# A change to a kernel

A Trainium2 kernel in Tile. Each change is traced through the code before it is run; then its result is given, and at the end why.

## The inputs

From the reference program:

~~~python
D_MODEL = 1024
BATCH = 1
SEQ = 512
DEPTH = 2
CHUNK = 64
N_MIXERS = 2
N_SB_LAYERS = (DEPTH + 1) // 2
N_RG_LAYERS = DEPTH // 2
SB_HEADS = 16
SB_HEAD_DIM = D_MODEL // SB_HEADS
Q_BLOCK = 128
RG_WIDTH = D_MODEL
RG_BLOCKS = 16
RG_BLOCK_DIM = RG_WIDTH // RG_BLOCKS
RG_CONV = 4
RG_C = 8.0
D_FF = 4 * D_MODEL
EPS = 1e-6
kernel_name = 'hybrid_stickbreak_rglru_encoder'
_drawn_inputs = setup_inputs
def setup_inputs(seed: int = 0) -> dict:
    key = jax.random.key(seed)
    ks = jax.random.split(key, 20)
    f32 = jnp.float32
    res_scale = (2.0 * DEPTH) ** -0.5
    x = jax.random.normal(ks[0], (BATCH, SEQ, D_MODEL), f32)
    norm_mix = 1.0 + 0.02 * jax.random.normal(ks[1], (DEPTH, D_MODEL), f32)
    norm_mlp = 1.0 + 0.02 * jax.random.normal(ks[2], (DEPTH, D_MODEL), f32)
    mlp_w1 = jax.random.normal(ks[3], (DEPTH, D_MODEL, D_FF), f32) * D_MODEL ** -0.5
    mlp_w2 = jax.random.normal(ks[4], (DEPTH, D_FF, D_MODEL), f32) * (D_FF ** -0.5 * res_scale)
    sb_w_qkv = jax.random.normal(ks[5], (N_SB_LAYERS, D_MODEL, 3 * D_MODEL), f32) * D_MODEL ** -0.5
    sb_w_o = jax.random.normal(ks[6], (N_SB_LAYERS, D_MODEL, D_MODEL), f32) * (D_MODEL ** -0.5 * res_scale)
    rg_w_in = jax.random.normal(ks[7], (N_RG_LAYERS, D_MODEL, 2 * RG_WIDTH), f32) * D_MODEL ** -0.5
    rg_conv_w = jax.random.normal(ks[8], (N_RG_LAYERS, RG_CONV, RG_WIDTH), f32) * RG_CONV ** -0.5
    rg_conv_b = 0.01 * jax.random.normal(ks[9], (N_RG_LAYERS, RG_WIDTH), f32)
    rg_w_a = jax.random.normal(ks[10], (N_RG_LAYERS, RG_BLOCKS, RG_BLOCK_DIM, RG_BLOCK_DIM), f32) * RG_BLOCK_DIM ** -0.5
    rg_b_a = 0.01 * jax.random.normal(ks[11], (N_RG_LAYERS, RG_WIDTH), f32)
    rg_w_x = jax.random.normal(ks[12], (N_RG_LAYERS, RG_BLOCKS, RG_BLOCK_DIM, RG_BLOCK_DIM), f32) * RG_BLOCK_DIM ** -0.5
    rg_b_x = 0.01 * jax.random.normal(ks[13], (N_RG_LAYERS, RG_WIDTH), f32)
    u = jax.random.uniform(ks[14], (N_RG_LAYERS, RG_WIDTH), f32, 0.9, 0.999)
    s = u ** (1.0 / RG_C)
    rg_lambda = jnp.log(s) - jnp.log1p(-s)
    rg_w_o = jax.random.normal(ks[15], (N_RG_LAYERS, RG_WIDTH, D_MODEL), f32) * (RG_WIDTH ** -0.5 * res_scale)
    norm_final = 1.0 + 0.02 * jax.random.normal(ks[16], (D_MODEL,), f32)
    return {'x': x, 'norm_mix': norm_mix, 'norm_mlp': norm_mlp, 'mlp_w1': mlp_w1, 'mlp_w2': mlp_w2,
            'sb_w_qkv': sb_w_qkv, 'sb_w_o': sb_w_o, 'rg_w_in': rg_w_in, 'rg_conv_w': rg_conv_w,
            'rg_conv_b': rg_conv_b, 'rg_w_a': rg_w_a, 'rg_b_a': rg_b_a, 'rg_w_x': rg_w_x,
            'rg_b_x': rg_b_x, 'rg_lambda': rg_lambda, 'rg_w_o': rg_w_o, 'norm_final': norm_final}
def setup_inputs(seed=0):
    import zlib
    import numpy as np
    out = dict(_drawn_inputs(seed))
    spreads = {}
    factors = {'norm_mix': 4.687,
     'norm_mlp': 3.514,
     'rg_conv_b': 13.136,
     'rg_b_a': 64.0,
     'rg_b_x': 51.19,
     'norm_final': 8.1}
    for name, (base, spread) in spreads.items():
        noise = np.random.default_rng([zlib.crc32(name.encode()), seed]).standard_normal(out[name].shape)
        drawn = base * np.exp(spread * noise) if base else spread * noise
        out[name] = __import__('jax').numpy.asarray(drawn.astype(out[name].dtype))
    for name, factor in factors.items():
        out[name] = (out[name] * factor).astype(out[name].dtype)
    return out
~~~

## The kernel

This version passes the check below. Parts that the changes do not touch are left out, as marked.

~~~python
from contextlib import ExitStack, nullcontext
from itertools import chain, count, islice
import numpy as np
import concourse.bass as bass
import concourse.tile as tile
from concourse import mybir
from concourse.masks import make_identity
from concourse._compat import with_exitstack
F32 = mybir.dt.float32
F32R = mybir.dt.float32r
AF = mybir.ActivationFunctionType
ALU = mybir.AluOpType
PSUM = bass.MemoryType.PSUM
P = 128
S = 512
D = 1024
C = D // P
DFF = 4096
H = 16
HD = 64
EPS = 1e-6
RG_C = 8.0
SCALE = HD ** -0.5
START = [
# ... lines 25 to 28 left out
FIRST = [(0, 0), (0, 1), (1, 0), (1, 1), *((i, k) for k in range(2, C) for i in range(2))]
WARM = 10
CUT = 2
PACE = 23.7
SCORE0, SCORES = 12, 19
VAL0, VALS = 35, 21
LESS = 4
SUMS = 4
BROAD = 8
EARLY = 5
# ... lines 39 to 54 left out
):
    nc = tc.nc
    V, A, G, PE = nc.vector, nc.scalar, nc.gpsimd, nc.tensor
    const = ctx.enter_context(tc.tile_pool(name="const", bufs=1))
    wpool = ctx.enter_context(tc.tile_pool(name="wpool", bufs=4))
    work = ctx.enter_context(tc.tile_pool(name="work", bufs=2))
    psum = ctx.enter_context(tc.tile_pool(name="psum", bufs=2, space=PSUM))
    TAGS = ("acc", "acc", "t", "t", "o", "o")
    turn = [0]
    def bank(tag=None):
        if tag is None:
            tag = TAGS[turn[0] % len(TAGS)]
            turn[0] += 1
        return psum.tile([P, S], F32, tag=tag, name=f"ps_{tag}")
    def f(ap):
        return ap.bitcast(F32)
    colt = const.tile([P, cols.shape[1]], F32, tag="colt", name="colt")
    def col(name):
        o, n = COLS[name]
        return colt[:, o : o + n]
    ones = const.tile([P, P], F32, tag="ones", name="ones")
    V.memset(ones, 1.0)
    ident = const.tile([P, P], F32, tag="ident", name="ident")
    make_identity(nc, ident)
    eps_t = const.tile([P, 1], F32, tag="eps", name="eps_t")
    V.memset(eps_t, EPS)
    A.activation(work.tile([P, 1], F32, tag="rt", name="early"), eps_t, AF.Sqrt)
    xgh = const.tile([P, C, S], F32R, tag="xgh", name="xgh")
    xgl = const.tile([P, C, S], F32R, tag="xgl", name="xgl")
    bh = const.tile([P, C, S], F32R, tag="bh", name="bh")
    bl = const.tile([P, C, S], F32R, tag="bl", name="bl")
    def halves(gname, c, xc):
        g = col(gname)[:, c : c + 1]
        A.activation(xgh[:, c, :], xc, AF.Identity, scale=g)
        return V.scalar_tensor_tensor(
            xgl[:, c, :], xc, g, f(xgh[:, c, :]), ALU.mult, ALU.subtract
        )
    def inv_rms(ps):
        r = work.tile([P, S], F32, tag="r", name="r")
        A.activation(r, ps, AF.Sqrt, bias=eps_t, scale=1.0 / D)
        V.reciprocal(r, r)
        return r
    class Squares:
        def __init__(self):
            self.acc = work.tile([P, S], F32, tag="ssq", name="ssq", bufs=1)
            self.begun = False
        def chunk(self, c, xc, last=None, pool=None):
            if not self.begun:
                self.begun = True
                A.activation(self.acc, xc, AF.Square)
            else:
                sq = (pool or work).tile([P, S], F32, tag="sq", name="sq")
                A.activation(sq, xc, AF.Square)
                if last is None:
                    G.tensor_tensor(self.acc, self.acc, sq, ALU.add)
                else:
                    with tc.issue_after(last.ins):
                        self.last = V.tensor_tensor(self.acc, self.acc, sq, ALU.add)
        def inv_rms(self):
            ps = bank("z")
            PE.matmul(ps, ones, self.acc, start=True, stop=True)
            return inv_rms(ps)
    def slab_parts(src, cuts):
        raw = wpool.tile([P, C, P], F32, tag="raw", name="raw", bufs=3)
        wh = wpool.tile([P, C, P], F32R, tag="wh", name="wh")
        wl = wpool.tile([P, C, P], F32R, tag="wl", name="wl")
        def fetch(i, queue=nc.sync):
            k = slice(*cuts[i : i + 2])
            queue.dma_start(out=raw[:, k, :], in_=src[:, k, :])
        def part(i):
            k = slice(*cuts[i : i + 2])
            A.copy(wh[:, k, :], raw[:, k, :])
            V.tensor_tensor(wl[:, k, :], raw[:, k, :], f(wh[:, k, :]), ALU.subtract)
        return wh, wl, fetch, part
    wpools, rawpools = [wpool], [wpool]
    slabs, loads = count(), count()
    adding, behind = [False], [None]
    def slab(src, cut=1, ks=range(C)):
        raws = rawpools[next(loads) % len(rawpools)]
        raw = raws.tile([P, C, P], F32, tag="raw", name="raw", bufs=3 if raws is wpool else 1)
        k = slice(ks.start, ks.stop)
        nc.sync.dma_start(out=raw[:, k, :], in_=src[:, k, :])
        pool = wpools[next(slabs) % len(wpools)]
        wh = pool.tile([P, C, P], F32R, tag="wh", name="wh")
        wl = pool.tile([P, C, P], F32R, tag="wl", name="wl")
        for i in range(cut):
            k = slice(ks.start + i * len(ks) // cut, ks.start + (i + 1) * len(ks) // cut)
            A.copy(wh[:, k, :], raw[:, k, :])
            if adding[0]:
                G.tensor_scalar(wl[:, k, :], f(wh[:, k, :]), -1.0, None, ALU.mult)
                G.dma_start(out=wl[:, k, :], in_=raw[:, k, :], accum_op=ALU.add)
            else:
                with tc.issue_after(behind[0]) if behind[0] else nullcontext():
                    V.tensor_tensor(wl[:, k, :], raw[:, k, :], f(wh[:, k, :]), ALU.subtract)
        return wh, wl
    def three(ps, ah, al, wh, wl, start, stop):
        PE.matmul(ps, wh, ah, start=start, stop=False)
        PE.matmul(ps, wl, ah, start=False, stop=False)
        PE.matmul(ps, wh, al, start=False, stop=stop)
    def dense(src, ah, al, tag=None, halves=None, ks=range(C), ps=None):
        wh, wl = halves or slab(src, ks=ks)
        ps = bank(tag) if ps is None else ps
        for k in ks:
            three(ps, ah[:, k, :], al[:, k, :], wh[:, k, :], wl[:, k, :], k == ks[0], k == ks[-1])
        return ps
    def beside(ws, ah, al, pss, at, ks=range(C)):
        for i, k in enumerate(ks):
            if i in at:
                at[i]()
            for ps, (wh, wl) in zip(pss, ws):
                three(ps, ah[:, k, :], al[:, k, :], wh[:, k, :], wl[:, k, :], i == 0, i == C - 1)
    ctx.enter_context(tc.manual_schedule(engines={mybir.EngineType.PE}))
    lams = {
        n: const.tile([P, C], F32, tag=f"lam_{n}", name=n)
        for n in ("ab", "pp", "den", "s1", "s2", "pl", "c8", "c4")
    }
    c8, c4 = lams["c8"], lams["c4"]
    def softplus():
        ab, pp, den, s1, s2, pl, _, _ = lams.values()
        lam = col("lam")
        V.tensor_scalar(ab, lam, -1.0, None, ALU.mult)
        V.tensor_tensor(ab, ab, lam, ALU.max)
        A.activation(pp, ab, AF.Sigmoid, scale=-1.0)
        yield
        V.tensor_scalar(den, pp, -1.0, 2.0, ALU.mult, ALU.add)
        V.reciprocal(den, den)
        V.tensor_tensor(s1, pp, den, ALU.mult)
        V.tensor_tensor(s2, s1, s1, ALU.mult)
        V.tensor_scalar(pl, s2, 1.0 / 17, 1.0 / 15, ALU.mult, ALU.add)
        for n in (13, 11, 9, 7, 5, 3, 1):
            V.tensor_tensor(pl, pl, s2, ALU.mult)
            V.tensor_scalar(pl, pl, 1.0 / n, None, ALU.add)
        V.tensor_tensor(pl, pl, s1, ALU.mult)
        V.tensor_scalar(den, lam, -1.0, 0.0, ALU.mult, ALU.max)
        V.scalar_tensor_tensor(c8, pl, 2.0, den, ALU.mult, ALU.add)
        V.tensor_scalar(c4, c8, RG_C * 0.5, None, ALU.mult)
        V.tensor_scalar(c8, c8, -RG_C, None, ALU.mult)
        yield
    soft = softplus()
    NB = S // P
    PAIRS = H // 2
    half = [slice(0, HD), slice(HD, P)]
    so, early = {}, {}
    home = ctx.enter_context(tc.tile_pool(name="home", bufs=1))
    HOMES = (*(("keep", 4),) * 4, *(("w3", 3),) * 3, ("osum", 1))
    def home_tile(tag, n, name):
        return home.tile([P, S], F32, tag=tag, name=name, bufs=n)
    with ExitStack() as actx:
        hp = actx.enter_context(tc.tile_pool(name="hp", bufs=2))
        sp = actx.enter_context(tc.tile_pool(name="sp", bufs=1))
        later = sp.tile([P, S], F32, tag="later", name="later")
# ... lines 206 to 211 left out
        for i in range(3):
            sc = sp.tile([P, S + 1], F32, tag=f"scan{i}", name=f"scan{i}")
            G.memset(sc[:, S : S + 1], 1.0)
            scans.append(sc)
        lasts = []
        for i in range(2):
            both = []
            for nm in ("h", "l"):
                t = sp.tile([P, 2 * P], F32R, tag=f"last{nm}{i}", name=f"last{nm}{i}")
                G.memset(f(t[:, :P]), 0.0)
                both.append(t)
            lasts.append(both)
        q, kh, kl, v, w = {}, {}, {}, {}, {}
        norm = {}
        def stacked(tag, parts):
            both = []
            for j in range(2):
                t = hp.tile([P, S], F32R, tag=f"{tag}{j}", name=f"{tag}{j}")
                for a, part in zip(half, parts):
                    nc.sync.dma_start(out=f(t[a, :]), in_=f(part[half[j], :]))
                both.append(t)
            return both
        def parted(x, tag):
            xh = hp.tile([P, S], F32R, tag=f"{tag}h", name=f"{tag}h", bufs=1)
            xl = hp.tile([P, S], F32R, tag=f"{tag}l", name=f"{tag}l", bufs=1)
            A.copy(xh, x)
            V.tensor_tensor(xl, x, f(xh), ALU.subtract)
            return xh, xl
        def q_halves(pair, ps):
            q[pair] = stacked("q", parted(ps, "x"))
        def first_halves(pq, pk):
            qh, ql = parted(pq, "x")
            h = hp.tile([P, S], F32R, tag="th", name="th", bufs=3)
            l = hp.tile([P, S], F32R, tag="tl", name="tl", bufs=3)
            A.copy(h, pk)
            V.tensor_tensor(l, pk, f(h), ALU.subtract)
            q[0], kh[0], kl[0] = [], [], []
            for j in range(2):
                for tag, two, to in (("q", (qh, ql), q), ("kh", (h, h), kh), ("kl", (l, l), kl)):
                    t = hp.tile([P, S], F32R, tag=f"{tag}{j}", name=f"{tag}{j}")
                    for a, part in zip(half, two):
                        nc.sync.dma_start(out=f(t[a, :]), in_=f(part[half[j], :]))
                    to[0].append(t)
        def k_halves(pair, ps):
            ks = hp.tile([P, S], F32, tag="ks", name="ks", bufs=1)
            V.tensor_tensor(ks, ps, norm["r"], ALU.mult)
            h, l = parted(ks, "x")
            kh[pair] = stacked("kh", (h, h))
            kl[pair] = stacked("kl", (l, l))
        def xg_step(ps, k, wh, wl):
            three(ps, xgh[:, k, :], xgl[:, k, :], wh[:, k, :], wl[:, k, :], k == 0, k == C - 1)
        def qk_steps(i, pair, then, halves=None, tag="acc"):
            if halves is None:
                behind[0] = lefts[-4].ins if len(lefts) > 3 else None
                with tc.issue_after(norm["copy"].ins):
                    halves = slab(w_qk[i, pair], CUT)
                behind[0] = None
            wh, wl = halves
            ps = bank(tag)
            for k in range(C):
                xg_step(ps, k, wh, wl)
                if k == C - 1:
                    then(pair, ps)
                yield
        warm = bank("z")
        for _ in range(WARM):
# ... lines 278 to 282 left out
        sums = work.tile([P, S], F32, tag="ssq", name="ssq", bufs=1)
        odd = hp.tile([P, S], F32, tag="ks", name="odd", bufs=1)
        sqs = [sums, odd, *(sc[:, :S] for sc in scans)]
        sqs += [work.tile([P, S], F32, tag=tag, name="sq") for tag in ("sq", "sq", "r")]
        others = {getattr(mybir.EngineType, e) for e in ("Activation", "DVE", "Pool", "SP")}
        with tc.manual_schedule(engines=others):
            for i in range(2):
                for j in range(2):
# ... lines 291 to 301 left out
            for kind, c in START:
                if kind == "x":
                    halves("mix0", c, xcs[c])
                elif kind != "s":
                    parts["qknm".index(kind)][3](c)
                else:
                    A.activation(sqs[c], xcs[c], AF.Square)
                    if c > 1:
                        e, acc = ((G, sums), (V, odd))[c % 2]
                        e.tensor_tensor(acc, acc, sqs[c], ALU.add)
            V.tensor_tensor(sums, sums, odd, ALU.add)
            for i, k in FIRST:
                xg_step(first[i], k, *parts[i][:2])
            first_halves(*first)
        def inverse():
# ... lines 317 to 322 left out
            rc, rp, rn = (work.tile([P, NB], F32, tag=n, name=n, bufs=1) for n in ("rc", "rp", "rn"))
            diag = work.tile([P, S], F32, tag="sq", name="diag")
            with tc.high_priority():
                norm["root"] = A.activation(rc, pc[:, :NB], AF.Sqrt, bias=eps_t, scale=1.0 / D)
                V.reciprocal(rc, rc)
# ... lines 328 to 336 left out
            r = work.tile([P, S], F32, tag="r", name="r")
# ... lines 338 to 341 left out
        def v_steps(m, tags=("acc",) * NB):
# ... lines 343 to 351 left out
            for t in range(NB):
                ts = slice(t * P, (t + 1) * P)
                ps = bank(tags[t])[:, : 2 * P]
                for k in range(C):
# ... lines 356 to 359 left out
                    if k == C - 1:
                        vt = hp.tile([P, 4, P], F32R, tag=f"v{t}", name=f"v{t}")
                        pv = ps.rearrange("p (h d) -> p h d", h=4)
                        rc = norm["rc"][:, t : t + 1]
                        A.activation(vt[:, :, :HD], pv, AF.Identity, scale=rc)
                        V.scalar_tensor_tensor(
                            vt[:, :, HD:], pv, rc, f(vt[:, :, :HD]), ALU.mult, ALU.subtract
                        )
                        v[m, t] = vt
                    if k % 2:
                        yield
        def so_part(c):
            wh, wl = slab(w_so[c], ks=range(EARLY))
            ps = bank("acc")
            for k in range(EARLY):
                three(ps, bh[:, k, :], bl[:, k, :], wh[:, k, :], wl[:, k, :], k == 0, k == EARLY - 1)
                if k == EARLY - 1:
                    early[c] = hp.tile([P, S], F32, tag="early", name="early")
                    A.copy(early[c], ps)
                yield
        def so_steps(c, tag):
            wh, wl = slab(w_so[c], CUT)
            ps = bank(tag)
            so[c] = ps, wh, wl
            for k in range(C - 2):
                three(ps, bh[:, k, :], bl[:, k, :], wh[:, k, :], wl[:, k, :], k == 0, False)
                yield
        def so_more(c, k):
            ps, wh, wl = so[c]
            three(ps, bh[:, k, :], bl[:, k, :], wh[:, k, :], wl[:, k, :], False, k == C - 1)
            yield
        def so_late(c, tag, k0):
            ps = bank(tag)
            so[c] = ps, *late[c]
            for k in range(k0, C - 1):
                wh, wl = late[c]
                three(ps, bh[:, k, :], bl[:, k, :], wh[:, k, :], wl[:, k, :], k == k0, False)
                yield
        class Spread:
            def __init__(self, tiles, k0):
                self.tiles = [t.rearrange("p (k f) -> p k f", f=P) for t in tiles]
                self.k0 = k0
            def __getitem__(self, at):
                k = at[1] - self.k0
                return self.tiles[k // 4][:, k % 4, :]
        def late_slab(c, k0, tags):
            raw = wpool.tile([P, C, P], F32, tag="raw", name="raw", bufs=3)
            nc.sync.dma_start(out=raw[:, k0:, :], in_=w_so[c][:, k0:, :])
            n = (C - k0 + 3) // 4
            tiles = [hp.tile([P, S], F32R, tag=t, name=t) for t in tags]
            for i in range(n):
                a, b = k0 + 4 * i, min(k0 + 4 * i + 4, C)
                h, l = (t[:, : (b - a) * P].rearrange("p (k f) -> p k f", f=P) for t in tiles[i::n])
                A.copy(h, raw[:, a:b, :])
                V.tensor_tensor(l, raw[:, a:b, :], f(h), ALU.subtract)
            late[c] = Spread(tiles[:n], k0), Spread(tiles[n:], k0)
        late = {}
        turns = [0]
        def score_steps(pair):
            for j in range(2):
                for qb in range(NB):
                    n = (qb + 1) * P
                    nn = max(n, 2 * P)
                    lhsT = q[pair][j][:, qb * P : n]
                    z = bank("z")
                    PE.matmul(z[:, :nn], lhsT, kh[pair][j][:, :nn], start=True, stop=False)
                    PE.matmul(z[:, :nn], lhsT, kl[pair][j][:, :nn], start=False, stop=True)
                    keep = home_tile("keep", 4, "keep")
                    pool = home if qb == NB - 1 else hp
                    wt = pool.tile([P, n], F32, tag=f"w{qb}", name=f"w{qb}", bufs=3)
                    if pair == 0:
                        V.tensor_tensor(keep[:, :n], z[:, :n], norm["r"][:, :n], ALU.mult)
                        z = keep
                    A.activation(wt, z[:, :n], AF.Sigmoid, scale=norm["rp"][:, qb : qb + 1])
                    A.activation(keep[:, :n], z[:, :n], AF.Sigmoid, scale=norm["rn"][:, qb : qb + 1])
                    t = wt[:, qb * P : n]
                    G.affine_select(
                        t, t, pattern=[[-1, P]], compare_op=ALU.is_gt,
                        fill=0.0, base=0, channel_multiplier=1,
                    )
                    sc = scans[turns[0] % 3]
                    turns[0] += 1
                    V.tensor_tensor_scan(
                        sc[:, S - n : S][:, ::-1], keep[:, :n][:, ::-1], later[:, S - n :][:, ::-1],
                        1.0, ALU.mult, ALU.max,
                    )
                    G.tensor_tensor(wt, wt, sc[:, S - n + 1 : S + 1], ALU.mult)
                    w[pair, j, qb] = wt
                    yield
        lows, lefts = [], []
        def low():
            pair, o = lows.pop()
            V.tensor_tensor(bl[:, pair, :], o, f(bh[:, pair, :]), ALU.subtract)
        def value_steps(pair):
            po, ready, left = {}, {}, {}
            o = None
            def turn(j, kb):
                n = S - kb * P
                tr = bank("t")
                for qb in range(kb, NB):
                    PE.transpose(
                        tr[:, (qb - kb) * P : (qb - kb + 1) * P],
                        w[pair, j, qb][:, kb * P : (kb + 1) * P], ident,
                    )
                if kb < NB - 1:
                    th = hp.tile([P, S], F32R, tag="th", name="th", bufs=3)
                    tl = hp.tile([P, S], F32R, tag="tl", name="tl", bufs=3)
                    dh, dl, q0 = th[:, :n], tl[:, :n], kb * P
                    ready[j, kb] = dh, dl, q0
                else:
                    mh, ml = lasts[j]
                    dh, dl, q0 = mh[:, P:], ml[:, P:], (kb - 1) * P
                    ready[j, kb] = mh, ml, q0
                with tc.high_priority():
                    A.copy(dh, tr[:, :n])
                    left[j, kb] = V.tensor_tensor(dl, tr[:, :n], f(dh), ALU.subtract)
                lefts.append(left[j, kb])
            def times(j, kb):
                nonlocal o
                if o is None:
                    o = home_tile("osum", 1, "osum")
                if kb == 0:
                    po[j] = bank("o")
                mh, ml, q0 = ready[j, kb]
                vt = v[pair // 2, kb][:, pair % 2 * 2 + j, :]
                PE.matmul(po[j][:, q0:], vt, mh, start=kb == 0, stop=False)
                PE.matmul(po[j][:, q0:], vt, ml, start=False, stop=kb == NB - 1)
                if kb == NB - 1:
                    tmp = hp.tile([HD, S], F32, tag="otmp", name="otmp", bufs=1)
                    A.copy(tmp, po[j][HD:, :])
                    V.tensor_tensor(o[half[j], :], po[j][:HD, :], tmp, ALU.add)
            order = [(j, kb) for j in range(2) for kb in range(NB)]
            for i, g in enumerate(order):
                turn(*g)
                yield
                if i == 1:
                    yield
                if i == 2 and lows:
                    with tc.issue_after(left[order[1]].ins):
                        low()
                if i > 1:
                    times(*order[i - 2])
                    yield
            for g in order[-2:]:
                times(*g)
                yield
            A.copy(bh[:, pair, :], o)
            lows.append((pair, o))
            if pair == PAIRS - 1:
                low()
            yield
        fill = []
        def qk(pair):
            if pair == 1:
                return [
                    (qk_steps(0, pair, q_halves, parts[2][:2], "t"), C),
                    (qk_steps(1, pair, k_halves, parts[3][:2], "o"), C),
                ]
            return [(qk_steps(1, pair, k_halves), C), (qk_steps(0, pair, q_halves), C)]
        for p in range(1, PAIRS):
            if p > 1 and p % 2 == 0:
                values = v_steps(p // 2)
            fill += qk(p)
            if p == 1:
                fill += [(v_steps(0, ("acc", "acc", "t", "o")), 2 * C)]
            else:
                fill += [(islice(values, C), C)]
        fill += [(so_part(c), EARLY) for c in (4, 5)]
# ... lines 528 to 530 left out
        LATE = sum(n for _, n in fill)
        fill += [(so_late(4, "t", EARLY), 2), (so_late(5, "t", EARLY), 2), (so_late(6, "o", 0), C - 1)]
        chains = []
        for p in range(PAIRS):
            less = LESS * (p == PAIRS - 1)
            chains += [
                [score_steps(p), 8, SCORE0 + PACE * p, SCORES - less],
# ... lines 538 to 542 left out
        due = sorted(
            (start + i * span / n, x, i)
            for x, (gen, n, start, span) in enumerate(chains) for i in range(n)
        )
        done = 0
        for i in range(n_fill):
# ... lines 549 to 553 left out
            if i == LATE:
# ... lines 555 to 557 left out
                for c in early:
                    G.tensor_tensor(x[c], x[c], early[c], ALU.add)
            next(steps)
            if i in (SUMS, BROAD):
                next(inv)
            if i == LATE // 2:
                next(soft)
            while done < len(due) and due[done][0] < i + 1:
                next(chains[due[done][1]][0])
                done += 1
        for _, x, _ in due[done:]:
            next(chains[x][0])
        for gen in (steps, *(c[0] for c in chains)):
            assert next(gen, None) is None
        for c in range(C - 1):
            for _ in so_more(c, C - 1):
                pass
            if c == 0:
                so_next = {C - 1: slab(w_so[C - 1], CUT)}
        x.append(home_tile(*HOMES[7], "x"))
        nc.sync.dma_start(out=x[7], in_=xT[:, 7, :])
    def add_x(c, ps):
        V.tensor_tensor(x[c], x[c], ps, ALU.add)
    def residual(srcs, gname, begun={}, ready={}, burst=False):
        sq = Squares()
        for c in range(C):
            add_x(c, begun[c][0] if c in begun else dense(srcs[c], bh, bl, halves=ready.get(c)))
            last = halves(gname, c, x[c])
            if not burst:
                sq.chunk(c, x[c])
        if burst:
            with tc.tile_pool(name="squares", bufs=C - 1) as pool:
                for c in range(C):
                    sq.chunk(c, x[c], last, pool)
        return sq
    sq = residual(w_so, "mlp0", so, so_next, burst=True)
    NQ = DFF // D
    HS = S // 2
    BLOCKS = 7
    class Mlp:
        PRODUCTS = {
            "P1": (0, "b11", None, "X", 0, False),
            "P5": (4, "b11", "b12", "V", 3, False),
            "P6": (5, "b11", "b22", "X", 1, True),
            "P3": (6, "b22", None, "V", 1, False),
            "P7": (1, "b12", "b22", "X", 3, True),
            "P2": (2, "b21", None, "W", 0, False),
            "P4": (3, "b11", "b21", "X", 2, False),
        }
        SOURCES = {"b11": (0, 0), "b12": (0, 1), "b21": (1, 0), "b22": (1, 1)}
        BANKS = "oottaazz"
        def __init__(self, ctx, layer, sq):
            self.layer, self.sq, self.r = layer, sq, None
            self.mp = ctx.enter_context(tc.tile_pool(name=f"mlp{layer}", bufs=2))
            self.c = [
                self.mp.tile([P, 2, S], F32, tag=f"c{i}", name=f"c{i}", bufs=1) for i in range(4)
            ]
            self.begun, self.a = set(), {}
            self.turns = count()
            self.blocks = ExitStack()
            self.bp = self.blocks.enter_context(tc.tile_pool(name=f"blocks{layer}", bufs=2))
            self.u, self.raws = {}, {}
        def y(self, t, h):
            return self.c[t // 2 * 2 + h][:, t % 2, :]
        def bank(self):
            tag = self.BANKS[next(self.turns) % 8]
            return bank("acc" if tag == "a" else tag)
        def squared(self, q4, c, ready=None):
            if self.r is None:
                def norm():
                    self.r = self.sq.inv_rms()
                self.first = [self.bank() for _ in range(2)]
                ws = [slab(w_m1[self.layer, i]) for i in range(2)]
                beside(ws, xgh, xgl, self.first, {4: norm} if self.layer else {})
                if self.r is None:
                    self.first.append(self.bank())
                    beside([slab(w_m1[self.layer, 2])], xgh, xgl, self.first[2:], {4: norm})
            if self.first:
                ps = self.first.pop(0)
            else:
                ps = dense(
                    w_m1[self.layer, q4 * C + c], xgh, xgl, halves=ready, ps=self.bank()
                )
            j, a = divmod(c, 2)
            if a == 0:
                self.u[j] = self.mp.tile([P, BLOCKS, HS], F32, tag="u", name="u", bufs=1)
# ... lines 644 to 647 left out
        def sums(self, j):
            u = self.u[j]
            for out, x, y, op in (
                (4, 1, 3, ALU.subtract), (5, 4, 0, ALU.subtract), (6, 5, 2, ALU.add),
                (1, 0, 1, ALU.subtract),
            ):
                V.tensor_tensor(u[:, out, :], u[:, x, :], u[:, y, :], op)
        def split(self, j):
# ... lines 656 to 663 left out
            else:
                h, l = (
                    self.bp.tile([P, BLOCKS, HS], F32R, tag=t, name=t) for t in ("sh", "sl")
                )
            u = self.u[j]
            A.copy(h, u)
            self.ready = V.tensor_tensor(l, u, f(h), ALU.subtract)
            self.a[j] = h, l
        def weights(self, q4, g, tag):
            return w_dn[self.layer, q4, g, *self.SOURCES[tag]]
        def load(self, q4):
            for g in range(2):
                for tag in ("b11", "b12", "b22"):
                    t = self.bp.tile([P, 2, S], F32, tag=tag, name=tag)
                    nc.sync.dma_start(out=t, in_=self.weights(q4, g, tag))
                    self.raws[tag, g] = t
        def operand(self, raw):
            pool = wpools[next(slabs) % len(wpools)]
            wh = pool.tile([P, C, P], F32R, tag="wh", name="wh")
            wl = pool.tile([P, C, P], F32R, tag="wl", name="wl")
            wh, wl = (t.rearrange("p (j k) f -> p j (k f)", j=2) for t in (wh, wl))
            A.copy(wh, raw)
            self.split_last = V.tensor_tensor(wl, raw, f(wh), ALU.subtract)
            return wh, wl
        def block(self, q4, name, g, far):
            _, b, to, *_ = self.PRODUCTS[name]
            if b == "b21":
                t = wpool.tile([P, C, P], F32, tag="raw", name="raw", bufs=3)
                t = t.rearrange("p (j k) f -> p j (k f)", j=2)
                nc.sync.dma_start(out=t, in_=self.weights(q4, g, b))
                self.raws[b, g] = t
            raw = self.raws[b, g]
            if name in far:
                G.dma_start(out=raw, in_=self.weights(q4, g, to), accum_op=ALU.add)
            elif to:
                ahead = None
                if far and (name, g) != ("P5", 0):
                    ahead = self.ready if name == "P5" else self.third
                with tc.issue_after(ahead.ins) if ahead else nullcontext():
                    V.tensor_tensor(raw, raw, self.raws[to, g], ALU.add)
            return self.operand(raw)
        def times(self, name, g, i, w, ps, new, cols=slice(0, S)):
            block = self.PRODUCTS[name][0]
            ts = slice(i * P, (i + 1) * P)
            wh, wl = w
            for jj in range(2):
                h, l = self.a[2 * g + jj]
                first, last = new and g == jj == 0, g == jj == 1
                for n, (x, y) in enumerate(((h, wh), (h, wl), (l, wh))):
                    PE.matmul(
                        ps, x[:, block, ts], y[:, jj, cols], start=first and n == 0,
                        stop=last and n == 2, skip_group_check=not new,
                    )
        def collect(self, name, i, ps, cols=slice(0, S)):
            out, less = self.PRODUCTS[name][4:]
            y = self.c[out][:, i, cols]
            if (out, i) in self.begun:
                V.tensor_tensor(y, y, ps, ALU.subtract if less else ALU.add)
            else:
                self.begun.add((out, i))
                A.activation(y, ps, AF.Copy, scale=-1.0 if less else 1.0)
        def down(self, q4, far=(), end=None):
            sums = {}
            def product(name, g):
                w = self.block(q4, name, g, far)
                to = self.PRODUCTS[name][3]
                new = name in ("P1", "P5", "P2")
                if to not in sums:
                    sums[to] = [self.bank() for _ in range(2)]
                for i in range(2):
                    self.times(name, g, i, w, sums[to][i], new)
                if g:
                    for i in range(2):
                        self.collect(name, i, sums[to][i])
            if end is None:
                for name in ("P1", "P5", "P6", "P3", "P7", "P2", "P4"):
                    for g in range(2):
                        product(name, g)
                return
            for g in range(2):
                for name in ("P1", "P5", "P2"):
                    product(name, g)
            self.third = self.split_last
            for name in ("P6", "P3", "P7"):
                for g in range(2):
                    product(name, g)
            end([self.block(q4, "P4", g, far) for g in range(2)], sums["X"])
        def quarters(self, between, far, end):
            loaded = {}
            for q4 in range(NQ):
                last = q4 == NQ - 1
                for c in range(2 * (q4 > 0), C):
                    with tc.high_priority() if last and c > C - 3 else nullcontext():
                        self.squared(q4, c, loaded.pop(c, None))
                        if c % 2:
                            self.sums(c // 2)
                            self.split(c // 2)
                    if last and c == C - 3:
                        loaded = {i: slab(w_m1[self.layer, q4 * C + i]) for i in (C - 2, C - 1)}
                    if c == 3 - 3 * (q4 == 0):
                        self.load(q4)
                    between(q4, c)
                if last:
                    self.down(q4, far, end)
                    break
                for c in range(2):
                    self.squared(q4 + 1, c)
                self.down(q4)
                self.sums(0)
                self.split(0)
            self.blocks.close()
    with ExitStack() as mctx:
        mlp = Mlp(mctx, 0, sq)
        squares = Squares()
        last = {}
        def feature(c, tag):
            pt = bank(tag)
            for t in range(NB):
                PE.transpose(
                    pt[:, t * P : (t + 1) * P], mlp.y(t, c // 4)[:, c % 4 * P : (c % 4 + 1) * P],
                    ident,
                )
            add_x(c, pt)
            last["low"] = halves("mix1", c, x[c])
        def end(ws, xs):
            for i in range(2):
                for g in range(2):
                    mlp.times("P4", g, i, ws[g], xs[i], False)
                mlp.collect("P4", i, xs[i])
                if i == 0:
                    for c in range(4, C):
                        feature(c, "zzoo"[c - 4])
                        squares.chunk(c, x[c])
        def between(q4, c):
            if (q4, c) == (0, C - 1):
                next(soft)
        mlp.quarters(between, ("P7", "P4"), end)
        begin = [bank("acc") for _ in range(2)]
        beside(
            [slab(w_in[C + i]) for i in range(2)], xgh, xgl, begin,
            {
                1: lambda: [feature(c, "z") for c in range(2)],
# ... lines 806 to 808 left out
        )
        behind[0] = last["low"].ins
        third = slab(w_in[C + 2])
        behind[0] = None
        sq = squares
        with tc.tile_pool(name="squares", bufs=4) as pool:
# ... lines 815 to 817 left out
    wmore = wctx.enter_context(tc.tile_pool(name="wmore", bufs=2))
    wpools[:] = [wpool, wpool, wmore]
    rawpools[:] = [wpool, wpool, wpool, wmore]
    with ExitStack() as rctx:
        rp1 = rctx.enter_context(tc.tile_pool(name="rp1", bufs=1))
        rp2 = rctx.enter_context(tc.tile_pool(name="rp2", bufs=2))
        graws = []
        for i in range(2):
            t = rp1.tile([P, 2, P], F32, tag=f"graw{i}", name=f"graw{i}")
            G.memset(t, 0.0)
            graws.append(t)
        def gate_weights(c):
            raw = graws[c % 2]
            for j in range(2):
                a = slice(j * HD, (j + 1) * HD)
                nc.sync.dma_start(out=raw[a, :, a], in_=w_gate[a, c])
            wh = rp2.tile([P, 2, P], F32R, tag="gh", name="gh", bufs=3)
            wl = rp2.tile([P, 2, P], F32R, tag="gl", name="gl", bufs=3)
            A.copy(wh, raw)
            V.tensor_tensor(wl, raw, f(wh), ALU.subtract)
            return wh, wl
        cw = col("conv")
        r = None
        mark = None
        def after(act):
            return tc.issue_after(act.ins) if act is not None else nullcontext()
        xc, aa, om, z, hs, gin, gw = ({} for _ in range(7))
        TURNS = ["acc", "acc", "t", "t", "o", *("acc", "acc", "t", "t") * 3]
        turns = [0, 0]
        first = [*begin]
        def norm():
            nonlocal r
            r = sq.inv_rms()
        def dense_in(i):
            adding[0] = turns[0] >= 6
            if r is None:
                first.append(bank("t"))
                beside([third], xgh, xgl, first[2:], {4: norm})
            turns[0] += 1
            if first:
                return first.pop(0)
            behind[0] = sq.last.ins if turns[0] < 6 else None
            return dense(w_in[i], xgh, xgl, tag=TURNS[turns[0] - 1])
        def conv(c):
# ... lines 862 to 865 left out
            aa[c], xc[c], om[c] = (
                rp1.tile([P, S], F32, tag=t, name=t, bufs=n)
# ... lines 868 to 901 left out
        def recur(chunks):
            nonlocal mark
            for c in chunks:
                a0 = rp2.tile([P, S], F32, tag="a0", name="a0")
                d = rp2.tile([P, S], F32, tag="d", name="d")
# ... lines 907 to 920 left out
        def gate(c):
            ps = dense_in(c)
            z[c] = rp1.tile([P, S], F32, tag="z", name="z", bufs=6)
            V.tensor_tensor(z[c], ps, r, ALU.mult)
        def gated(chunks):
            for c in chunks:
                with after(mark), after(high):
                    A.activation(z[c], z[c], AF.Gelu_apprx_tanh)
                with after(low):
                    V.tensor_tensor(z[c], hs[c], z[c], ALU.mult)
                A.copy(bh[:, c, :], z[c])
                V.tensor_tensor(bl[:, c, :], z[c], f(bh[:, c, :]), ALU.subtract)
# ... lines 933 to 942 left out
        adding[0] = False
# ... lines 944 to 954 left out
    with ExitStack() as mctx:
        lp = mctx.enter_context(tc.tile_pool(name="last", bufs=1))
        mlp = Mlp(mctx, 1, sq)
        def between(q4, c):
            t = c - 2
            if q4 < NQ - 1 or t not in range(NB):
                return
            for h in range(2):
                pt = mlp.bank()
                for i in range(4):
                    PE.transpose(
                        pt[:, i * P : (i + 1) * P], x[4 * h + i][:, t * P : (t + 1) * P], ident
                    )
                V.tensor_tensor(mlp.y(t, h), mlp.y(t, h), pt, ALU.add)
        gb = lp.tile([P, D], F32, tag="gb", name="gb")
        nc.sync.dma_start(out=gb, in_=g_final.broadcast_to([P, D]))
        ss = lp.tile([P, NB, 3], F32, tag="ss", name="ss")
        bias = lp.tile([P, NB], F32, tag="bias", name="bias")
        def square(t, h, i, cols=slice(0, S), end=False):
            junk = work.tile([P, S], F32, tag="sq", name="junk")
            A.activation(
                junk[:, cols], mlp.y(t, h)[:, cols], AF.Square, accum_out=ss[:, t, i : i + 1]
            )
            if not end:
                A.activation(
                    bias[:, t : t + 1], ss[:, t, i : i + 1], AF.Identity,
                    bias=bias[:, t : t + 1] if i else eps_t, scale=1.0 / D,
                )
        def scaled(t, h, cols=slice(0, S)):
            y = mlp.y(t, h)[:, cols]
            G.tensor_tensor(y, y, gb[:, h * S : (h + 1) * S][:, cols], ALU.mult)
        def finish(t, h, i, cut=None):
            ts = slice(t * P, (t + 1) * P)
            rt = work.tile([P, 1], F32, tag="rt", name="rt")
# ... lines 989 to 999 left out
        def end(ws, xs):
            for t in range(2):
                square(t, 0, 0)
                scaled(t, 0)
                square(t, 1, 1, end=True)
                finish(t, 1, 1)
            for t in range(2, 4):
                square(t, 1, 0)
                scaled(t, 1)
            for g in range(2):
                mlp.times("P4", g, 0, ws[g], xs[0], False)
            mlp.collect("P4", 0, xs[0])
            square(2, 0, 1, end=True)
            finish(2, 0, 1)
            mlp.collect("P4", 1, xs[1])
            for i in range(2):
                cols = slice(i * HS, (i + 1) * HS)
                ps = mlp.bank()[:, :HS]
                for g in range(2):
                    mlp.times("P4", g, 1, ws[g], ps, True, cols)
                mlp.collect("P4", 1, ps, cols)
                square(3, 0, 1 + i, cols, end=i == 1)
                if i == 0:
                    scaled(3, 0, cols)
            finish(3, 0, 2, HS)
        mlp.quarters(between, ("P4",), end)
COLS = {}
# ... lines 1027 to 1033 left out
def _slabs(w):
    k, n = w.shape
    w = w.reshape(k // D, C, P, n // P, P).transpose(0, 3, 2, 1, 4)
    return np.ascontiguousarray(w.reshape(-1, P, C, P))
def _col(v):
    return v.reshape(-1, P).T
def kernel(**inputs):
# ... lines 1041 to 1069 left out
    args = [
        nc.dram_tensor(f"in_{k}", a.shape, mybir.dt.from_np(a.dtype), kind="ExternalInput").ap()
        for k, a in arrays.items()
    ]
    args.append(nc.dram_tensor("out_0", (S, D), F32, kind="ExternalOutput").ap())
# ... lines 1075 to 1079 left out
~~~

## The check

Each version is built for the chip and then run in the instruction-level simulator with its race detector on. The run must end, and the outputs must be finite and agree with the reference within bounds. A version can fail by a data race, a semaphore race, a deadlock, NaN or inf, wrong values, a read of memory that it has not written, or a refusal by the build. The simulator fills memory that was never written with NaN and refuses most reads of bytes that still belong to an earlier tile. Tile gives a tile its slot at its first write; tiles of one tag take their slots in the order in which the code first writes them, while other ready work may be reordered; a deadlock over slots is found when the kernel is built. The race detector takes semaphore waits and drains, with what follows from them, as order. Queue order serves between TensorE's matmuls and transposes, except in the row-tile case below; on another engine it does not order a compute instruction's write after an earlier compute instruction's read, whatever the distance. It also counts as data races, when nothing orders them, two engines on one PSUM bank and 32-partition quadrant, reads included; two matmuls from different row tiles of one tiling mode into one bank and quadrant; and two Pool instructions in which different Q7 cores both read or both write the same 16 partitions, the cores being counted from each operand's start partition. A wait on an engine's compute instruction covers its earlier compute instructions. Most reads of SBUF or PSUM bytes last written under another tensor's name are refused, padding included.

## Change 1, to the kernel above

~~~diff
--- before.py
+++ after.py
@@ -128,7 +128,9 @@
         return wh, wl, fetch, part
     wpools, rawpools = [wpool], [wpool]
     slabs, loads = count(), count()
-    adding, behind = [False], [None]
+    adding, behind, heads = [False], [None], [None]
+    def behind_act():
+        return tc.issue_after(heads[0]) if heads[0] else nullcontext()
     def slab(src, cut=1, ks=range(C)):
         raws = rawpools[next(loads) % len(rawpools)]
         raw = raws.tile([P, C, P], F32, tag="raw", name="raw", bufs=3 if raws is wpool else 1)
@@ -139,7 +141,8 @@
         wl = pool.tile([P, C, P], F32R, tag="wl", name="wl")
         for i in range(cut):
             k = slice(ks.start + i * len(ks) // cut, ks.start + (i + 1) * len(ks) // cut)
-            A.copy(wh[:, k, :], raw[:, k, :])
+            with behind_act():
+                A.copy(wh[:, k, :], raw[:, k, :])
             if adding[0]:
                 G.tensor_scalar(wl[:, k, :], f(wh[:, k, :]), -1.0, None, ALU.mult)
                 G.dma_start(out=wl[:, k, :], in_=raw[:, k, :], accum_op=ALU.add)
@@ -174,9 +177,10 @@
         lam = col("lam")
         V.tensor_scalar(ab, lam, -1.0, None, ALU.mult)
         V.tensor_tensor(ab, ab, lam, ALU.max)
-        A.activation(pp, ab, AF.Sigmoid, scale=-1.0)
-        yield
-        V.tensor_scalar(den, pp, -1.0, 2.0, ALU.mult, ALU.add)
+        with tc.issue_after((yield).ins):
+            A.activation(pp, ab, AF.Sigmoid, scale=-1.0)
+        with tc.issue_after((yield).ins):
+            V.tensor_scalar(den, pp, -1.0, 2.0, ALU.mult, ALU.add)
         V.reciprocal(den, den)
         V.tensor_tensor(s1, pp, den, ALU.mult)
         V.tensor_tensor(s2, s1, s1, ALU.mult)
@@ -191,6 +195,7 @@
         V.tensor_scalar(c8, c8, -RG_C, None, ALU.mult)
         yield
     soft = softplus()
+    next(soft)
     NB = S // P
     PAIRS = H // 2
     half = [slice(0, HD), slice(HD, P)]
@@ -262,10 +267,8 @@
             three(ps, xgh[:, k, :], xgl[:, k, :], wh[:, k, :], wl[:, k, :], k == 0, k == C - 1)
         def qk_steps(i, pair, then, halves=None, tag="acc"):
             if halves is None:
-                behind[0] = lefts[-4].ins if len(lefts) > 3 else None
                 with tc.issue_after(norm["copy"].ins):
                     halves = slab(w_qk[i, pair], CUT)
-                behind[0] = None
             wh, wl = halves
             ps = bank(tag)
             for k in range(C):
@@ -413,7 +416,7 @@
                 A.copy(h, raw[:, a:b, :])
                 V.tensor_tensor(l, raw[:, a:b, :], f(h), ALU.subtract)
             late[c] = Spread(tiles[:n], k0), Spread(tiles[n:], k0)
-        late = {}
+        late, marks = {}, {}
         turns = [0]
         def score_steps(pair):
             for j in range(2):
@@ -431,7 +434,9 @@
                         V.tensor_tensor(keep[:, :n], z[:, :n], norm["r"][:, :n], ALU.mult)
                         z = keep
                     A.activation(wt, z[:, :n], AF.Sigmoid, scale=norm["rp"][:, qb : qb + 1])
-                    A.activation(keep[:, :n], z[:, :n], AF.Sigmoid, scale=norm["rn"][:, qb : qb + 1])
+                    marks["keep"] = A.activation(
+                        keep[:, :n], z[:, :n], AF.Sigmoid, scale=norm["rn"][:, qb : qb + 1]
+                    )
                     t = wt[:, qb * P : n]
                     G.affine_select(
                         t, t, pattern=[[-1, P]], compare_op=ALU.is_gt,
@@ -446,7 +451,7 @@
                     G.tensor_tensor(wt, wt, sc[:, S - n + 1 : S + 1], ALU.mult)
                     w[pair, j, qb] = wt
                     yield
-        lows, lefts = [], []
+        lows = []
         def low():
             pair, o = lows.pop()
             V.tensor_tensor(bl[:, pair, :], o, f(bh[:, pair, :]), ALU.subtract)
@@ -471,9 +476,10 @@
                     dh, dl, q0 = mh[:, P:], ml[:, P:], (kb - 1) * P
                     ready[j, kb] = mh, ml, q0
                 with tc.high_priority():
-                    A.copy(dh, tr[:, :n])
+                    head = A.copy(dh, tr[:, :n])
                     left[j, kb] = V.tensor_tensor(dl, tr[:, :n], f(dh), ALU.subtract)
-                lefts.append(left[j, kb])
+                if pair in (0, PAIRS - 2, PAIRS - 1):
+                    heads[0], behind[0] = head.ins, left[j, kb].ins
             def times(j, kb):
                 nonlocal o
                 if o is None:
@@ -503,6 +509,7 @@
             for g in order[-2:]:
                 times(*g)
                 yield
+            heads[0] = behind[0] = None
             A.copy(bh[:, pair, :], o)
             lows.append((pair, o))
             if pair == PAIRS - 1:
@@ -561,7 +568,7 @@
             if i in (SUMS, BROAD):
                 next(inv)
             if i == LATE // 2:
-                next(soft)
+                soft.send(marks["keep"])
             while done < len(due) and due[done][0] < i + 1:
                 next(chains[due[done][1]][0])
                 done += 1
@@ -683,7 +690,7 @@
             wl = pool.tile([P, C, P], F32R, tag="wl", name="wl")
             wh, wl = (t.rearrange("p (j k) f -> p j (k f)", j=2) for t in (wh, wl))
             A.copy(wh, raw)
-            self.split_last = V.tensor_tensor(wl, raw, f(wh), ALU.subtract)
+            self.cut = V.tensor_tensor(wl, raw, f(wh), ALU.subtract)
             return wh, wl
         def block(self, q4, name, g, far):
             _, b, to, *_ = self.PRODUCTS[name]
@@ -698,7 +705,7 @@
             elif to:
                 ahead = None
                 if far and (name, g) != ("P5", 0):
-                    ahead = self.ready if name == "P5" else self.third
+                    ahead = self.ready if name == "P5" else self.before
                 with tc.issue_after(ahead.ins) if ahead else nullcontext():
                     V.tensor_tensor(raw, raw, self.raws[to, g], ALU.add)
             return self.operand(raw)
@@ -740,11 +747,11 @@
                     for g in range(2):
                         product(name, g)
                 return
-            for g in range(2):
-                for name in ("P1", "P5", "P2"):
+            for g, names in enumerate((("P1", "P5", "P2"), ("P1", "P2", "P5"))):
+                for name in names:
                     product(name, g)
-            self.third = self.split_last
             for name in ("P6", "P3", "P7"):
+                self.before = self.cut
                 for g in range(2):
                     product(name, g)
             end([self.block(q4, "P4", g, far) for g in range(2)], sums["X"])
@@ -796,7 +803,7 @@
                         squares.chunk(c, x[c])
         def between(q4, c):
             if (q4, c) == (0, C - 1):
-                next(soft)
+                soft.send(mlp.ready)
         mlp.quarters(between, ("P7", "P4"), end)
         begin = [bank("acc") for _ in range(2)]
         beside(
~~~

### Trace

1. Hunks in order.
 - `heads` and `behind_act()` are new: a Python list and a context that adds an issue edge.
 - `slab`: `A.copy(wh...)` now runs under `behind_act()`. Tags `wh`, `wl` and `raw` are unchanged.
 - `softplus`: it has three `yield`s now, and two of them receive an instruction. It touches `colt`, `ab`, `pp`, `den`.
 - `next(soft)` is added straight after `soft = softplus()`.
 - `qk_steps`: the `behind[0] = lefts[-4].ins ...` lines go.
 - `marks` is added, and `marks["keep"]` holds the second Sigmoid of a score step.
 - `lefts` is removed; `turn` sets `heads[0], behind[0]` for pairs 0, 6 and 7. `value_steps` clears both at its end.
 - The fill loop calls `soft.send(marks["keep"])`.
 - `operand` renames `split_last` to `cut`; `block` renames `third` to `before`.
 - `down`: for g = 1 the order is P1, P2, P5. `self.before = self.cut` is taken before each of P6, P3 and P7.
 - `between` of layer 0 calls `soft.send(mlp.ready)`.

2. `slab` with `behind_act()`. `heads[0]` holds `head.ins` of an `A.copy` written earlier, so the edge points backwards on ScalarE. The low half has `tc.issue_after(behind[0])` with a `V.tensor_tensor` written earlier. Could a later copy wait for one that needs it? The turn's copy `A.copy(dh, tr[:, :n])` reads the bank `tr`, filled by transposes of `w[pair, j, qb]` and `ident`. Those `w` tiles were made by score steps written before, so they depend on nothing in the new slab. The edge agrees with trace order and closes no cycle by itself.

3. When `adding[0]` is true the low half is done by `G.tensor_scalar` and an accumulating DMA. `adding[0]` becomes true only in `dense_in`, long after `heads[0] = behind[0] = None` at the end of pair 7. Does pair 0's reset come too early for anything? `None` only leads to `nullcontext()`. Nothing is read there.

4. Generator protocol of `softplus`. The first `next` runs `V.tensor_scalar(ab, lam, -1.0, None, ALU.mult)` and `V.tensor_tensor(ab, ab, lam, ALU.max)`, then stops at the first `(yield)`. The first `send` issues `A.activation(pp, ab, AF.Sigmoid, scale=-1.0)` and stops at the second `(yield)`. The second `send` issues the `den` line and the polynomial, and stops at the last bare `yield`. That makes one `next` and two `send`s for three stops, so no StopIteration comes. Before the change two `next` calls met two `yield`s. The count agrees.

5. Who writes the bytes that the moved `next(soft)` reads? `lam = col("lam")` is `colt[:, o : o + n]`. `colt` is made by `colt = const.tile([P, cols.shape[1]], F32, tag="colt", name="colt")`, which writes nothing. Every statement between that one and `soft = softplus()` is to be looked at:
 - `V.memset(ones, 1.0)` writes `ones`;
 - `make_identity(nc, ident)` writes `ident`;
 - `V.memset(eps_t, EPS)` writes `eps_t`;
 - the early `A.activation` writes a tile of tag `rt`;
 - `xgh`, `xgl`, `bh`, `bl` and `lams` are only `tile()` calls;
 - the rest are function and class definitions and plain Python assignments, plus `ctx.enter_context(tc.manual_schedule(...))`.
 None of these loads `cols` into `colt`.

6. Could a load hide in lines left out of that stretch? The last gap before it is lines 39 to 54, which ends at the `):` of the signature, so it comes before `nc = tc.nc` and before `colt` exists. The next gap is lines 206 to 211, after `later = sp.tile(...)`. Counting from `):` as line 55 puts `colt = const.tile` at line 71 and `return wh, wl, fetch, part` at line 128, which agrees with the header `@@ -128`. The hunk `@@ -191` puts `soft = softplus()` at line 193. So no line is missing from 55 to 193. The load of `colt` is therefore in a later unseen gap, since `halves("mix0", c, xcs[c])` needs it in the START loop.

7. Could dependency tracking save the read? Tile records dependencies from the order in which instructions are traced. The `V.tensor_scalar` over `lam` is traced first and the DMA into `colt` later. The edge that results is a write after a read: the DMA waits for the VectorE read, never the reverse. `colt` has also had no first write when it is read, so it has not even a slot by the rule of first write. No schedule gives the read the values of `cols`. In the earlier code the same two VectorE lines ran at `i == LATE // 2`, well after START, so they read loaded bytes. The suspicion holds: `ab` is computed from never-written `colt`.

8. Consequence if nothing stopped the read. `ab` would hold NaN, `pp`, `c8` and `c4` would follow, and the recurrence decay of layer 1 would carry it on. The read of unwritten memory comes before any of that.

9. `soft.send(marks["keep"])`. Score steps of pair 0 begin at due time `SCORE0` = 12, and `n_fill` covers dozens of units per pair over seven pairs, so by `LATE // 2` the key exists. The mark is a ScalarE instruction and the block traces a ScalarE activation, so the edge is on one engine.

10. `soft.send(mlp.ready)` at `(0, C - 1)`. In `quarters`, c = 7 is odd, so `self.split(3)` runs before `between(0, 7)` and sets `self.ready` in a printed line. It is a VectorE instruction before a VectorE one. Part of `split` is left out, but not this assignment.

11. `down` with `end`. At g = 0 the names P1, P5, P2 allot `X`, `V`, `W`; at g = 1 all three are already in `sums`, so the banks do not change. P2's raw is `b21` of tag `raw`; P5's is `b11` with `b12` added. They share no raw tile, so the swap leaves the sums alone. P1 at g = 1 still reads plain `b11` before P5 adds to it. P1 and P2 both go to output 0 in the old relative order, so `begun` is set by P1 first.

12. `self.before = self.cut`. `cut` is set by every `operand` call, and six have run before P6. For P7 and P4 of layer 0 `name in far` takes the DMA path. For layer 1, P4 reads `self.before` as set before P7. The edges all point backwards. No remaining `self.third` or `lefts` use appears in the printed lines.

13. Weighing. The edge hunks, the product swap and the generator count close. The moved `next(soft)` reads `colt` before any instruction writes it, on every schedule, because trace order fixes it. It comes first in the kernel, ahead of any race or numeric effect. The forecast is a read of memory that was never written; NaN further on is the less likely label for the same fault.

Verdict before the run: it reads memory that it has not written, or goes out of bounds (chance of passing: 3 in 100).

### Result

The version read memory that it had not written, or went out of bounds.

~~~text
RuntimeError: Attempt to read data for sbuf tensor colt_67 (id: 6) accessed memory that's uninitialized
~~~

## Trying a fix

Steps 5 to 7 of the trace found this fault. The tensor `colt_67` in the message is `colt`, read through `lam = col("lam")` by the `next(soft)` that the change adds. That call is needed before a `send`, so the repair keeps it and puts both reads after the first `yield`.

~~~diff
--- before.py
+++ after.py
@@ -176,7 +176,8 @@
         ab, pp, den, s1, s2, pl, _, _ = lams.values()
         lam = col("lam")
+        mark = yield
         V.tensor_scalar(ab, lam, -1.0, None, ALU.mult)
         V.tensor_tensor(ab, ab, lam, ALU.max)
-        with tc.issue_after((yield).ins):
+        with tc.issue_after(mark.ins):
             A.activation(pp, ab, AF.Sigmoid, scale=-1.0)
         with tc.issue_after((yield).ins):
~~~

The early `next(soft)` now traces no instruction. The first `send` traces both reads of `lam` at `LATE // 2`, where the passing kernel had them, after the load of `colt`. The generator still stops three times for one `next` and two `send` calls, and no tile is added. What remains is that the first fault hid a second one, in the new issue edges or in the swapped products; those edges point backwards, so a pass is likely. Chance of passing: 87 in 100.

The patched version passed the check.

The pass confirms that the order of `lam`'s reads was the fault and that no second fault hid behind it in the simulator; the patched version was not run on a chip. The patch cures it, and gives up only the early trace of the two VectorE lines. Moving `next(soft)` below the START loop would likely do too. The new edges and the product swap passed together, none tested alone.

## Why change 1 failed

The rule is the check's: most reads need bytes already written, this VectorE read of `colt` among them, and tracking by trace order can only put a later load behind the reads. Before the change the first `next(soft)` came at `i == LATE // 2`, after `halves("mix0", ...)` had already used the loaded columns. On a chip the reads would take whatever bytes SBUF held, and `c8` and `c4` would be wrong: harm by the code, not run.

The trace in hindsight. The forecast was right, and by the real cause. Steps 5 to 7 decided it; step 6 closed the only way out by showing that no line is left out between the `colt` tile and `soft = softplus()`.
Step 12 is false in "For layer 1, P4 reads `self.before` as set before P7": layer 1 passes `("P4",)` as `far`, so P4 takes the `G.dma_start` branch, and P7 is the one that reads that value. Step 7's point about the slot decided nothing: the build finished, and the simulator refused the read because the bytes were uninitialized.
Step 11 gives a wrong reason in "so `begun` is set by P1 first": `down` with `end` runs only in the last quarter, and `begun` has held output 0 since P1 of the first quarter, so the swap has no bearing on it.
That the load lies in a later gap was inferred from left-out lines.

To carry over. When a generator gains an early `next`, list every instruction before its first `yield` and check that the bytes each one reads already have a writer traced at that point.
